# A change to a kernel

A Trainium2 kernel in Tile. Each change is traced through the code before it is run; then its result is given, and at the end why.

## The inputs

From the reference program:

~~~python
D_MODEL = 1024
BATCH = 1
SEQ = 256
DEPTH = 2
RET_HEADS = 4
RET_DK = 64
RET_DV = 128
RET_CHUNK = 128
ROPE_BASE = 10000.0
POOL_GROUPS = 4
POOL_DIM = 128
POOL_WINDOWS = (2, 4, 8, 16)
GDN_HEADS = 4
GDN_DK = 128
GDN_DV = 128
GDN_CONV = 4
GDN_CHUNK = 64
BRANCH_W = 512
N_BRANCH = 3
MOE_GROUPS = 4
MOE_EXPERTS_PER_GROUP = 4
MOE_TOP_K = 2
MOE_HIDDEN = 512
N_EXPERTS = MOE_GROUPS * MOE_EXPERTS_PER_GROUP
DEEPNORM_ALPHA = (2 * DEPTH) ** 0.25
DEEPNORM_BETA = (8 * DEPTH) ** -0.25
LN_EPS = 1e-5
RMS_EPS = 1e-6
IN_SIZES = (RET_HEADS * RET_DK, RET_HEADS * RET_DK, RET_HEADS * RET_DV, RET_HEADS * RET_DV,
            POOL_GROUPS * POOL_DIM,
            GDN_HEADS * GDN_DK, GDN_HEADS * GDN_DK, GDN_HEADS * GDN_DV, GDN_HEADS * GDN_DV,
            GDN_HEADS, GDN_HEADS,
            N_BRANCH * D_MODEL)
IN_COLS = sum(IN_SIZES)
kernel_name = "hybrid_retention_pool_gdn_hiermoe_deepnorm"
~~~

The reference program's inputs, by name, type and shape:

~~~text
x: float32 [1, 256, 1024]
w_in: float32 [2, 1024, 7176]
pool_w: float32 [2, 4, 128, 128]
pool_scale: float32 [2, 512]
conv_w: float32 [2, 4, 1536]
A_log: float32 [2, 4]
dt_bias: float32 [2, 4]
gdn_norm_w: float32 [2, 128]
w_branch: float32 [2, 3, 512, 1024]
w_out: float32 [2, 1024, 1024]
ln1_g: float32 [2, 1024]
ln1_b: float32 [2, 1024]
router_coarse_w: float32 [2, 1024, 4]
router_coarse_b: float32 [2, 4]
router_fine_w: float32 [2, 1024, 16]
router_fine_b: float32 [2, 16]
w_gate: float32 [2, 16, 1024, 512]
w_up: float32 [2, 16, 1024, 512]
w_down: float32 [2, 16, 512, 1024]
ln2_g: float32 [2, 1024]
ln2_b: float32 [2, 1024]
~~~

## The kernel

This version passes the check below. Parts that the changes do not touch are left out, as marked.

~~~python
import math
from contextlib import ExitStack
import numpy as np
import concourse.bass as bass
import concourse.tile as tile
from concourse import mybir
from concourse._compat import with_exitstack
F32 = mybir.dt.float32
F32R = mybir.dt.float32r
I32 = mybir.dt.int32
BF16 = mybir.dt.bfloat16
AF = mybir.ActivationFunctionType
ALU = mybir.AluOpType
AX = mybir.AxisListType
ET = mybir.EngineType
PSUM = bass.MemoryType.PSUM
P = 128
T = 256
D = 1024
# ... lines 20 to 24 left out
SLOTS = 32
NE = 16
BIG = 1e30
COL = {"rqk": 0, "rv": 512, "rg": 1024, "pu": 1536, "gq": 2048, "gk": 2560, "gv": 3072, "gz": 3584,
       "ba": 4096, "gate": 4104}
GROUPS = (0, 2, 1, 3)
# ... lines 31 to 45 left out
def make_consts():
# ... lines 47 to 63 left out
    for w in WINDOWS:
        cnt = np.minimum(t + 1, w)
# ... lines 66 to 84 left out
def trunk(ctx: ExitStack, tc: tile.TileContext, x, w_in, pool_w, pool_scale, conv_w, A_log, dt_bias, gdn_norm_w,
# ... lines 86 to 89 left out
    cpool = ctx.enter_context(tc.tile_pool(name="cpool", bufs=1))
# ... lines 91 to 93 left out
    pg_ = ctx.enter_context(tc.tile_pool(name="pg", bufs=1, space=PSUM))
    uid = [0]
    def mk(shape, tag, dt=F32, bufs=1, pool_=None):
        uid[0] += 1
        return (pool_ or pool).tile(shape, dt, tag=tag, name=f"{tag}_{uid[0]}", bufs=bufs)
    def ps_a():
        return mk([P, 512], "a", bufs=4, pool_=pa)
    turn = [0]
    def ps_t():
        turn[0] += 1
        if turn[0] > 0 and turn[0] % 4 == 0:
            return mk([P, 512], "g", bufs=1, pool_=pg_)
        return mk([P, 512], "t", bufs=3, pool_=pt)
    def ps4():
        return ps_t().rearrange("p (h i) -> p h i", h=4)
    def ps2():
        return ps_t().rearrange("p (h i) -> p h i", h=2)
    def page(tag, dt=F32, bufs=1, n=1024):
        return mk([P, n], tag, dt, bufs)
    def h4(t):
        return t.rearrange("p (h i) -> p h i", h=4)
# ... lines 115 to 117 left out
        if name in dbg:
            nc.gpsimd.dma_start(dbg[name], ap)
    def small(tag, shape, dt=F32, bufs=1):
        return mk(shape, "s_" + tag, dt, bufs)
    xt = cpool.tile([P, 2, D], F32, name="xt")
    cst = cpool.tile([P, DENSE_0], F32, name="cst")
    for b in range(2):
        nc.sync.dma_start(xt[:, b, :], x[0, b * P:(b + 1) * P, :])
        if b == 0:
# ... lines 127 to 132 stand in the diff
            return cst[:, o:o + w]
        if o < DENSE_1:
            return Mb[8][:, o - DENSE_0:o - DENSE_0 + w]
        return Mb[9][:, o - DENSE_1:o - DENSE_1 + w]
    ident, lt, maskd, tri, ones = C("ident"), C("lt"), C("maskd"), C("tri"), C("ones")
    sel8, selr, sel4 = C("sel8"), C("selr"), C("sel4")
    mlev = C("mlev").rearrange("p (l i) -> p l i", l=6)
    iota = C("iota")
    band0 = C("band")[:, 0:1024].rearrange("p (g t) -> p g t", g=4)
    band1 = C("band")[:, 1024:1536].rearrange("p (g t) -> p g t", g=4)
    decay = C("decay").rearrange("p (h t) -> p h t", h=4)
    cosb = C("cos").rearrange("p (b f) -> p b f", b=2)
    sinb = C("sin").rearrange("p (b f) -> p b f", b=2)
# ... lines 146 to 158 left out
    ring = list(R)
    def unit(src, cond=None):
        r = ring.pop(0)
        ring.append(r)
        view = r.rearrange("p (a b) -> p a b", a=src.shape[1])
        if cond is None:
            nc.sync.dma_start(view, src)
        else:
            nc.sync.dma_start(view, src, cond=cond)
        return view
    def rows(ap2):
        return ap2.rearrange("(p k) c -> p k c", p=P)
    def kp(ap2):
        return ap2.rearrange("(k p) c -> p k c", p=P)
    last_pow = [None]
# ... lines 174 to 177 left out
        last_pow[0] = nc.gpsimd.tensor_tensor(r, ve, C("mhalf")[:, 0:n], op=ALU.pow)
        return r
    def layer_norm(b, halves, g_bc, b_bc):
# ... lines 181 to 196 left out
        if b == 0:
            s = slice(512, 1024)
            nc.scalar.activation(xt[:, b, s], halves[1], AF.Identity, bias=nmr, scale=r)
            nc.gpsimd.tensor_mul(xt[:, b, s], xt[:, b, s], g_bc[:, s])
            nc.gpsimd.tensor_add(xt[:, b, s], xt[:, b, s], b_bc[:, s])
    def bcast(t, src, n):
        nc.gpsimd.dma_start(t[:, 0:n], src.to_broadcast([P, n]))
        return t[:, 0:n]
    def transpose_rows(src, b, evac):
        s = src.rearrange("p (c k) -> p k c", k=8)
        for q in range(2):
            p = ps4()
            for j in range(4):
                nc.tensor.transpose(p[:, j, :], s[:, 4 * q + j, :], ident)
            evac(p, slice(4 * q, 4 * q + 4), slice(b * P, (b + 1) * P))
    def split_evac(hi, lo):
        def f(p, ks, ts_):
            nc.scalar.copy(hi[:, ks, ts_], p)
# ... lines 215 to 222 stand in the diff
        return wh, wl
    def mm3(acc, hi, lo, wh, wl, first, last):
        nc.tensor.matmul(acc, hi, wh, start=first, stop=False)
        nc.tensor.matmul(acc, lo, wh, start=False, stop=False)
        nc.tensor.matmul(acc, hi, wl, start=False, stop=last)
    def mh(t):
        return t[:, None, :].to_broadcast([P, 4, P])
    def flat(v):
# ... lines 231 to 238 stand in the diff
            acc = [ps_a(), ps_a()]
            for hf in range(2):
                u = unit(rows(w_in[l])[:, 4 * hf:4 * hf + 4, c0:c0 + 512])
                for q in range(2):
                    wh, wl = split_w(flat(u[:, 2 * q:2 * q + 2, :]))
                    for kk in range(2):
                        k = 4 * hf + 2 * q + kk
                        s = slice(kk * 512, kk * 512 + 512)
                        for b in range(2):
                            mm3(acc[b], xh[:, k, tbs[b]], xl[:, k, tbs[b]], wh[:, s], wl[:, s], k == 0, k == 7)
# ... lines 249 to 255 stand in the diff
                load_prep()
            if ci == 2:
                nc.sync.dma_start(Mb[8][:, 0:DENSE_1 - DENSE_0], consts[:, DENSE_0:DENSE_1])
                nc.sync.dma_start(Mb[9][:, 0:CONST_W - DENSE_1], consts[:, DENSE_1:CONST_W])
            for hp in range(2):
                p = ps2()
                for hh in range(2):
                    h = 2 * hp + hh
                    for b in range(2):
                        nc.tensor.transpose(p[:, hh, tbs[b]], tok[:, b, h * P:(h + 1) * P], ident)
                for hh in range(2):
                    h = 2 * hp + hh
# ... lines 268 to 279 left out
        def sm(tag, shape=None):
# ... lines 281 to 320 left out
        for s, src in ((0, K), (1, Q)):
# ... lines 322 to 330 left out
        for hh in range(2):
# ... lines 332 to 341 left out
        brk, rqs = sm("brk"), sm("rqs")
# ... lines 343 to 350 left out
        pg = ps_t()[:, 0:8]
        nc.tensor.matmul(pg, lt, g.rearrange("p b h -> p (b h)"), start=True, stop=True)
        nc.vector.tensor_copy(gp.rearrange("p b h -> p (b h)"), pg)
        for b in range(2):
            gb = ps4()
# ... lines 356 to 408 left out
        for lev in range(1, 6):
            for b in range(2):
                ul = h4(page("ul", bufs=2, n=512))
# ... lines 412 to 415 left out
                zs = h4(page("zs", bufs=2, n=512))
# ... lines 417 to 440 left out
        for b in range(2):
            po = ps4()
            vn = h4(page("ul", bufs=2, n=512))
            for c in range(2):
# ... lines 445 to 466 left out
                else:
                    last = 64 * c + 63
                    for h in range(4):
                        nc.vector.scalar_tensor_tensor(Sst[:, h, :], Sst[:, h, :], E[:, b, h, last:last + 1],
                                                       p[:, h, :], op0=ALU.mult, op1=ALU.add)
            junk = page("t2", bufs=2, n=512)
            for h in range(4):
                nc.scalar.activation(GO[:, b, h, :], po[:, h, :], AF.Identity, scale=rqs[:, b, h:h + 1])
                nc.scalar.activation(junk[:, 0:P], GO[:, b, h, :], AF.Square, accum_out=oss[:, b, h:h + 1])
        nc.vector.tensor_scalar_mul(oss, oss, 1.0 / P)
        orr = rstd_of(oss.rearrange("p b h -> p (b h)"), 8, RMS_EPS, "orr")
        orr = orr.rearrange("p (b h) -> p b h", b=2)
        dump(f"gdn_o{l}", GO)
        mixed = [None, None]
        def new_y():
            return mk([P, 4, T], "yh", F32R), mk([P, 4, T], "yl", F32R)
        def lift(r, yh, yl):
# ... lines 484 to 490 stand in the diff
                    nc.scalar.activation(gates[b][:, half * 512:half * 512 + 512], acc[b], AF.Sigmoid)
            acc = [[ps_a(), ps_a()], [ps_a(), ps_a()]]
            us = [unit(kp(w_branch[l, r])[:, 2 * hf:2 * hf + 2, :]) for hf in range(2)]
            for half in range(2):
                s = slice(half * 512, half * 512 + 512)
                ws = [split_w(u[:, :, s], 512) for u in us]
                order = [(k, b) for k in range(2) for b in range(2)] + [(k, b) for b in range(2) for k in (2, 3)]
                for k, b in order:
                    wh, wl = ws[k // 2]
                    c = slice(k % 2 * 512, k % 2 * 512 + 512)
                    mm3(acc[b][half], yh[:, k, tbs[b]], yl[:, k, tbs[b]], wh[:, c], wl[:, c], k == 0, k == 3)
                for b in range(2):
                    if first:
                        nc.vector.tensor_tensor(mixed[b][:, s], acc[b][half], gates[b][:, s], op=ALU.mult)
                    else:
                        nc.vector.tensor_tensor(gates[b][:, s], acc[b][half], gates[b][:, s], op=ALU.mult)
                        (nc.gpsimd if r == 0 else nc.vector).tensor_add(mixed[b][:, s], mixed[b][:, s], gates[b][:, s])
        def transpose_y(src, b, yh, yl):
            p = ps4()
            for h in range(4):
                nc.tensor.transpose(p[:, h, :], src[:, h, :], ident)
# ... lines 512 to 518 stand in the diff
        rv = bh4(Mb[7][:, 0:1024])
        for b in range(2):
            nc.scalar.copy(rv[:, b], h4(acc[b]))
        rot = Mb[6][:, 0:1024].rearrange("p (b c) -> p b c", b=2)
        qkT = Mb[6][:, 1024:2048].rearrange("p (j t) -> p j t", j=4)
        for b in range(2):
            src = rtok[:, b, :].rearrange("p (h s f) -> p h s f", h=8, s=2)
            dst = rot[:, b, :].rearrange("p (h s f) -> p h s f", h=8, s=2)
            xc = page("t2", bufs=2, n=512).rearrange("p (h s f) -> p h s f", h=8, s=2)
            xs = page("t2", bufs=2, n=512).rearrange("p (h s f) -> p h s f", h=8, s=2)
            nc.gpsimd.tensor_mul(xc, src, cosb[:, b, None, None, :].to_broadcast([P, 8, 2, 32]))
            nc.gpsimd.tensor_mul(xs, src, sinb[:, b, None, None, :].to_broadcast([P, 8, 2, 32]))
            nc.vector.tensor_sub(dst[:, :, 0, :], xc[:, :, 0, :], xs[:, :, 1, :])
            nc.vector.tensor_add(dst[:, :, 1, :], xs[:, :, 0, :], xc[:, :, 1, :])
            p = ps4()
# ... lines 534 to 538 left out
        for hh in range(2):
# ... lines 540 to 549 left out
        for b in range(2):
# ... lines 551 to 555 left out
            nc.scalar.copy(ro[:, b], p)
# ... lines 557 to 559 left out
        rrs = rstd_of(rmv[:, :, 1], 8, LN_EPS, "rrs")
        acc = proj(COL["rg"])
        sg = bh4(Mb[6][:, 1024:2048])
        for b in range(2):
            nc.scalar.activation(sg[:, b], h4(acc[b]), AF.Silu)
        for b in range(2):
            for h in range(4):
                nc.vector.tensor_scalar(ro[:, b, h, :], ro[:, b, h, :], rmv[:, 4 * b + h, 0:1],
                                        rrs[:, 4 * b + h:4 * b + h + 1], op0=ALU.subtract, op1=ALU.mult)
# ... lines 569 to 575 stand in the diff
        nc.gpsimd.dma_start(pw, pool_w[l].rearrange("g c d -> c g d"))
        pT = sc0
        yh, yl = new_y()
        for q in range(2):
            p = ps2()
            for gg in range(2):
                gi = 2 * q + gg
                gs = slice(gi * P, (gi + 1) * P)
                nc.tensor.matmul(p[:, gg, 0:P], pu[:, 0, gs], band0[:, gi, 0:P], start=True, stop=True)
                nc.tensor.matmul(p[:, gg, P:T], pu[:, 0, gs], band0[:, gi, P:T], start=True, stop=False)
                nc.tensor.matmul(p[:, gg, P:T], pu[:, 1, gs], band1[:, gi, :], start=False, stop=True)
            nc.vector.tensor_copy(pT[:, 2 * q:2 * q + 2, :], p)
            p = ps2()
            for gg in range(2):
                gi = 2 * q + gg
                nc.tensor.matmul(p[:, gg, :], pw[:, gi, :], pT[:, gi, :], start=True, stop=True)
            for gg in range(2):
                gi = 2 * q + gg
# ... lines 594 to 598 left out
        yh, yl = new_y()
        for b in range(2):
            transpose_y(ro[:, b], b, yh, yl)
        lift(0, yh, yl)
        acc = proj(COL["gz"])
        nwb = bcast(sm("row", [P, P]), gdn_norm_w[l:l + 1, :], P)
        nwz = Dm
        for b in range(2):
            nc.scalar.activation(nwz[:, b], h4(acc[b]), AF.Silu)
            nc.gpsimd.tensor_mul(nwz[:, b], nwz[:, b], mh(nwb))
            for h in range(4):
                nc.vector.scalar_tensor_tensor(GO[:, b, h, :], GO[:, b, h, :], orr[:, b, h:h + 1], nwz[:, b, h, :],
                                               op0=ALU.mult, op1=ALU.mult)
        yh, yl = new_y()
        for b in range(2):
            transpose_y(GO[:, b], b, yh, yl)
# ... lines 615 to 626 stand in the diff
            ws = [split_w(u[:, kk, :]) for kk in range(2)]
            order = [(kk, b) for kk in range(2) for b in range(2)] if u4 < 3 else [(kk, b) for b in range(2) for kk in range(2)]
            for kk, b in order:
                k = 2 * u4 + kk
                wh, wl = ws[kk]
                for half in range(2):
                    s = slice(half * 512, half * 512 + 512)
                    mm3(acc[b][half], mxh[:, k, tbs[b]], mxl[:, k, tbs[b]], wh[:, s], wl[:, s], k == 0, k == 7)
        for b in range(2):
            for half in range(2):
                s = slice(half * 512, half * 512 + 512)
                nc.vector.scalar_tensor_tensor(xt[:, b, s], xt[:, b, s], ALPHA, acc[b][half], op0=ALU.mult, op1=ALU.add)
            layer_norm(b, [xt[:, b, 0:512], xt[:, b, 512:1024]], lng, lnb)
        dump(f"x1_{l}", xt)
        wr = small("wsm", [P, 8, 32])
        nc.vector.memset(wr, 0.0)
        nc.gpsimd.dma_start(wr[:, :, 0:4], rows(rc_w[l]))
        nc.gpsimd.dma_start(wr[:, :, 4:20], rows(rf_w[l]))
        rbn, rb = small("rbn", [P, 20]), small("rb", [P, 20])
        nc.gpsimd.dma_start(rbn[:, 0:4], rc_b[l:l + 1, :].to_broadcast([P, 4]))
        nc.gpsimd.dma_start(rbn[:, 4:20], rf_b[l:l + 1, :].to_broadcast([P, 16]))
# ... lines 648 to 654 stand in the diff
            transpose_rows(xt[:, b, :], b, ev32)
        p = ps_t()
        for i in range(2):
            for j in range(4):
                k = 4 * i + j
                nc.tensor.matmul(p[32 * j:32 * j + 32, 0:T], wr[:, k, :], xT[:, k, :],
                                 start=i == 0, stop=i == 1, tile_position=(0, 32 * j))
        part = page("zs", bufs=2, n=512)
        nc.vector.tensor_copy(part[:, 0:T], p[:, 0:T])
        plg = ps_t()[:, 0:40].rearrange("p (b c) -> p b c", b=2)
        for b in range(2):
            routed = nc.tensor.matmul(plg[:, b, :], part[:, tbs[b]], selr, start=True, stop=True)
        lg = small("lg", [P, 2, 20])
        nc.vector.tensor_tensor(lg, plg, rb[:, None, :].to_broadcast([P, 2, 20]), op=ALU.add)
        acc = [[ps_a(), ps_a()], [ps_a(), ps_a()]]
        aid = small("row", [P, P])
        nc.gpsimd.tensor_scalar_mul(aid, ident, ALPHA)
        def start_acc(b, after):
            with tc.issue_after(after.ins):
# ... lines 674 to 685 stand in the diff
        other = lg5[:, :, None, :].to_broadcast([P, 10, 4, 4])
        own = lg5[:, :, :, None].to_broadcast([P, 10, 4, 4])
        ge, gt = (page("ul", bufs=2, n=160).rearrange("p (b x) -> p b x", b=2) for _ in range(2))
        beat = small("beat", [P, 2, 5, 4])
        nc.vector.tensor_tensor(ge.rearrange("p b (g e o) -> p (b g) e o", g=5, e=4), other, own, op=ALU.is_ge)
        nc.vector.tensor_tensor(gt.rearrange("p b (g e o) -> p (b g) e o", g=5, e=4), other, own, op=ALU.is_gt)
        nc.vector.tensor_tensor(ge, ge, C("before")[:, None, :].to_broadcast([P, 2, 80]), op=ALU.mult)
        nc.vector.tensor_tensor(ge, ge, gt, op=ALU.max)
        nc.vector.tensor_reduce(beat.rearrange("p b g e -> p (b g e)"),
                                ge.rearrange("p b (x o) -> p (b x) o", o=4), axis=AX.X, op=ALU.add)
        ohg = small("ohg", [P, 2, 4])
        nc.vector.tensor_scalar(ohg, beat[:, :, 0, :], 0.0, None, op0=ALU.is_equal)
        fine = beat[:, :, 1:5, :]
        og = ohg[:, :, :, None].to_broadcast([P, 2, 4, 4])
        sel = small("sel", [P, 2, 4, 4], BF16)
        for b in range(2):
            nc.vector.scalar_tensor_tensor(sel[:, b].rearrange("p e g -> p g e"), fine[:, b], 1.5, og[:, b],
                                           op0=ALU.is_lt, op1=ALU.mult)
        sel = sel.rearrange("p b e g -> p (b e g)")
        pp = ps_t()[:, 0:48]
        nc.tensor.matmul(pp[:, 0:32], trib, sel, start=True, stop=False)
# ... lines 707 to 734 stand in the diff
        e2, w1 = small("e2", [P, 2]), small("w1", [P, 2])
        for b in range(2):
            nc.vector.scalar_tensor_tensor(oh1[:, b], fine[:, b], 0.0, og[:, b], op0=ALU.is_equal, op1=ALU.mult)
            nc.vector.scalar_tensor_tensor(oh2[:, b], fine[:, b], 1.0, og[:, b], op0=ALU.is_equal, op1=ALU.mult)
        nc.vector.tensor_reduce(mx, lg[:, :, 0:4], axis=AX.X, op=ALU.max)
        nc.vector.tensor_sub(dif, oh2, oh1)
        nc.vector.tensor_sub(ce, lg[:, :, 0:4], b4(mx))
        nc.vector.tensor_mul(dif, dif, lg[:, :, 4:20].rearrange("p b (g e) -> p b g e", g=4))
        nc.scalar.activation(ce, ce, AF.Exp)
        nc.vector.tensor_reduce(e2, dif.rearrange("p b g e -> p b (g e)"), axis=AX.X, op=ALU.add)
        nc.vector.tensor_reduce(pg, ce, axis=AX.X, op=ALU.add)
        nc.scalar.activation(e2, e2, AF.Exp)
        nc.vector.reciprocal(pg, pg)
        nc.vector.tensor_scalar_add(w1, e2, 1.0)
        nc.vector.reciprocal(w1, w1)
        nc.vector.tensor_mul(w1, w1, pg)
        nc.vector.tensor_mul(e2, e2, w1)
        comb = small("comb", [P, 2, 4, 4])
        for b in range(2):
            nc.vector.tensor_scalar_mul(oh1[:, b], oh1[:, b], w1[:, b:b + 1])
        for b in range(2):
            nc.vector.scalar_tensor_tensor(comb[:, b].rearrange("p e g -> p g e"), oh2[:, b], e2[:, b:b + 1], oh1[:, b],
# ... lines 757 to 951 stand in the diff
    for b in range(2):
        nc.sync.dma_start(out[0, b * P:(b + 1) * P, :], xt[:, b, :])
_INS = ["x", "w_in", "pool_w", "pool_scale", "conv_w", "A_log", "dt_bias", "gdn_norm_w", "w_branch", "w_out",
        "ln1_g", "ln1_b", "router_coarse_w", "router_coarse_b", "router_fine_w", "router_fine_b",
        "w_gate", "w_up", "w_down", "ln2_g", "ln2_b"]
_OUTS = [((1, T, D), "float32")]
def kernel(**inputs):
    import concourse.bacc as _bacc
    from concourse.bass_utils import run_bass_kernel_spmd as _run
# ... lines 961 to 963 left out
    for name in _INS + ["consts"]:
        a = np.ascontiguousarray(inputs[name])
        arrays[f"in_{name}_dram"] = a
        args.append(nc.dram_tensor(f"in_{name}_dram", a.shape, mybir.dt.from_np(a.dtype), kind="ExternalInput").ap())
    for i, (shape, dtype) in enumerate(_OUTS):
        dt = mybir.dt.from_np(np.dtype(dtype))
        args.append(nc.dram_tensor(f"out_{i}_dram", shape, dt, kind="ExternalOutput").ap())
# ... lines 971 to 974 left out
~~~

## The check

Each version is built for the chip and then run in the instruction-level simulator with its race detector on. The run must end, and the outputs must be finite and agree with the reference within bounds. A version can fail by a data race, a semaphore race, a deadlock, NaN or inf, wrong values, a read of memory that it has not written, or a refusal by the build. The simulator fills memory that was never written with NaN and refuses most reads of bytes that still belong to an earlier tile. Tile gives a tile its slot at its first write; tiles of one tag take their slots in the order in which the code first writes them, while other ready work may be reordered; a deadlock over slots is found when the kernel is built.

## Change 1, to the kernel above

~~~diff
--- before.py
+++ after.py
@@ -127,6 +127,14 @@
             nc.sync.dma_start(cst[:, 0:FIRST_W], consts[:, 0:FIRST_W])
     R = [mk([P, 2048], f"R{i}") for i in range(5)]
     Mb = [mk([P, 2048], f"M{i}") for i in range(10)]
+    T16 = mk([P, 2048], "T16")
+    toks = [T16[:, 0:1024], T16[:, 1024:2048]]
+    whs, wls = [], []
+    def nxt(slots):
+        slots.append(slots.pop(0))
+        return slots[-1]
+    def slots(dt):
+        return [mk([P, 2048], n, dt) for n in ("X1", "X2", "W0", "W1")]
     def C(name):
         o, w = CONST[name]
         if o < DENSE_0:
@@ -215,8 +223,8 @@
             nc.vector.tensor_sub(lo[:, ks, ts_], p, hi[:, ks, ts_])
         return f
     def split_w(src, n=None):
-        wh = mk([P, 1024], "wh", F32R, 3)
-        wl = mk([P, 1024], "wl", F32R, 2)
+        wh = nxt(whs)
+        wl = nxt(wls)
         h, lo = (wh, wl) if n is None else (w.rearrange("p (k n) -> p k n", n=n) for w in (wh, wl))
         nc.scalar.copy(h, src)
         nc.vector.tensor_sub(lo, src, h)
@@ -231,8 +239,10 @@
         return v.rearrange("p a b -> p (a b)")
     tbs = [slice(0, P), slice(P, T)]
     for l in range(DEPTH):
-        xh = mk([P, 8, T], "xh", F32R)
-        xl = mk([P, 8, T], "xl", F32R)
+        X1, X2, W0, W1 = slots(F32R)
+        whs[:] = [W0[:, 0:1024], W0[:, 1024:2048], mk([P, 1024], "W2", F32R)]
+        wls[:] = [W1[:, 0:1024], W1[:, 1024:2048]]
+        xh, xl = (t.rearrange("p (k t) -> p k t", k=8) for t in (X1, X2))
         for b in range(2):
             transpose_rows(xt[:, b, :], b, split_evac(xh, xl))
         def proj(c0):
@@ -249,7 +259,7 @@
             return acc
         def gdn_conv(which, ci, cv):
             acc = proj(COL[which])
-            tok = page("tok", bufs=2).rearrange("p (b c) -> p b c", b=2)
+            tok = nxt(toks).rearrange("p (b c) -> p b c", b=2)
             for b in range(2):
                 nc.scalar.copy(tok[:, b, :], acc[b])
             if l == 0 and ci == 1:
@@ -484,7 +494,7 @@
             first = mixed[0] is None
             if first:
                 mixed[:] = [page(f"mix{b}") for b in range(2)]
-            gates = [page("tok", bufs=2) for b in range(2)]
+            gates = [nxt(toks) for b in range(2)]
             for half in range(2):
                 acc = proj(COL["gate"] + r * 1024 + half * 512)
                 for b in range(2):
@@ -512,7 +522,7 @@
             nc.scalar.copy(yh[:, :, tbs[b]], p)
             nc.vector.tensor_sub(yl[:, :, tbs[b]], p, yh[:, :, tbs[b]])
         acc = proj(COL["rqk"])
-        rtok = page("tok", bufs=2).rearrange("p (b c) -> p b c", b=2)
+        rtok = nxt(toks).rearrange("p (b c) -> p b c", b=2)
         for b in range(2):
             nc.scalar.copy(rtok[:, b, :], acc[b])
         acc = proj(COL["rv"])
@@ -569,7 +579,7 @@
             nc.gpsimd.tensor_mul(ro[:, b], ro[:, b], sg[:, b])
         dump(f"ret{l}", ro)
         acc = proj(COL["pu"])
-        pu = page("tok", bufs=2).rearrange("p (b c) -> p b c", b=2)
+        pu = nxt(toks).rearrange("p (b c) -> p b c", b=2)
         for b in range(2):
             nc.scalar.copy(pu[:, b, :], acc[b])
         pw = h4(page("t2", bufs=2, n=512))
@@ -615,12 +625,11 @@
         lift(2, yh, yl)
         for b in range(2):
             dump(f"mixed{l}_{b}", mixed[b])
-        mxh = mk([P, 8, T], "xh", F32R)
-        mxl = mk([P, 8, T], "xl", F32R)
+        mxh, mxl = xh, xl
         for b in range(2):
             transpose_rows(mixed[b], b, split_evac(mxh, mxl))
-        lng = bcast(page("tok", bufs=2), ln1_g[l:l + 1, :], D)
-        lnb = bcast(page("tok", bufs=2), ln1_b[l:l + 1, :], D)
+        lng = bcast(nxt(toks), ln1_g[l:l + 1, :], D)
+        lnb = bcast(nxt(toks), ln1_b[l:l + 1, :], D)
         acc = [[ps_a(), ps_a()], [ps_a(), ps_a()]]
         for u4 in range(4):
             u = unit(rows(w_out[l])[:, 2 * u4:2 * u4 + 2, :])
@@ -648,7 +657,8 @@
         for at, g in enumerate(GROUPS):
             nc.gpsimd.tensor_copy(rb[:, at:at + 1], rbn[:, g:g + 1])
             nc.gpsimd.tensor_copy(rb[:, 4 + 4 * at:8 + 4 * at], rbn[:, 4 + 4 * g:8 + 4 * g])
-        xT = mk([P, 8, T], "xh")
+        X1, X2, W0, W1 = slots(F32)
+        xT = X1.rearrange("p (k t) -> p k t", k=8)
         def ev32(p, ks, ts_):
             nc.scalar.copy(xT[:, ks, ts_], p)
         for b in range(2):
@@ -674,12 +684,6 @@
                 for half in range(2):
                     nc.tensor.matmul(acc[b][half], aid, xt[:, b, half * 512:half * 512 + 512], start=True, stop=False)
         start_acc(0, routed)
-        xth = [mk([P, D], "wh", F32R, 3) for b in range(2)]
-        xtl = [mk([P, D], "wl", F32R, 2) for b in range(2)]
-        for b in range(2):
-            nc.scalar.copy(xth[b], xt[:, b, :])
-            with tc.issue_after(last_pow[0].ins):
-                nc.gpsimd.tensor_sub(xtl[b], xt[:, b, :], xth[b])
         def b4(t):
             return t[:, :, None].to_broadcast([P, 2, 4])
         lg5 = lg.rearrange("p b (g e) -> p (b g) e", g=5)
@@ -707,28 +711,36 @@
         nc.tensor.matmul(pp[:, 16:32], onesb, sel[:, 0:16], start=False, stop=True)
         nc.tensor.matmul(pp[:, 32:48], onesb, sel[:, 0:16], start=True, stop=False)
         counted = nc.tensor.matmul(pp[:, 32:48], onesb, sel[:, 16:32], start=False, stop=True)
-        start_acc(1, counted)
         pos = small("pos", [P, 2, 16])
         nc.vector.scalar_tensor_tensor(pos.rearrange("p b e -> p (b e)"), pp[:, 0:32], 1.0, sel, op0=ALU.add, op1=ALU.mult)
-        G = mk([P, 2, NE, SLOTS], "wh", F32R, 3)
-        for b in range(2):
-            nc.vector.tensor_tensor(G[:, b], pos[:, b, :, None].to_broadcast([P, NE, SLOTS]),
-                                    iota[:, None, 0:SLOTS].to_broadcast([P, NE, SLOTS]), op=ALU.is_equal)
+        G2 = page("t2", bufs=2, n=512).rearrange("p (i b e s) -> p i b e s", i=2, b=2, e=4)
+        def quad_slots(q):
+            G = G2[:, q % 2]
+            for b in range(2):
+                nc.vector.tensor_tensor(G[:, b], pos[:, b, 4 * q:4 * q + 4, None].to_broadcast([P, 4, SLOTS]),
+                                        iota[:, None, 0:SLOTS].to_broadcast([P, 4, SLOTS]), op=ALU.is_equal)
+            return [G[:, b].rearrange("p e s -> p (e s)") for b in range(2)]
+        xks = [xt[:, b, :].rearrange("p (c k) -> p k c", k=8) for b in range(2)]
+        xgs = [X1[:, 1024 * i:1024 * i + 1024].rearrange("p (k s) -> p k s", k=8) for i in range(2)]
+        def gather(dst, picks, ks, turns):
+            p = ps_t()
+            width = dst.shape[2]
+            view = p[:, 0:len(ks) * width].rearrange("p (k s) -> p k s", s=width)
+            for i, k in enumerate(ks):
+                for b in range(2):
+                    done = nc.tensor.matmul(view[:, i, :], xks[b][:, k, :], picks[b], start=b == 0, stop=b == 1)
+            if turns % 2:
+                nc.vector.tensor_copy(dst[:, ks[0]:ks[-1] + 1, :], view)
+            else:
+                nc.scalar.copy(dst[:, ks[0]:ks[-1] + 1, :], view)
+            return done
+        Gq = quad_slots(0)
         cnt = small("cnt", [P, 16], I32)
         nc.vector.tensor_copy(cnt, pp[:, 32:48])
-        turn[0] += 1
-        xg = [mk([P, 4, NE * SLOTS], "xl"), mk([P, 4, NE * SLOTS], "xh")]
-        for k in range(8):
-            p = ps_t()
-            for b in range(2):
-                for i, xx in enumerate((xth[b], xtl[b])):
-                    nc.tensor.matmul(p, xx.rearrange("p (c k) -> p k c", k=8)[:, k, :],
-                                     G[:, b].rearrange("p e s -> p (e s)"), start=b + i == 0, stop=b + i == 2)
-            if k % 2:
-                nc.scalar.copy(xg[k // 4][:, k % 4, :], p)
-            else:
-                nc.vector.tensor_copy(xg[k // 4][:, k % 4, :], p)
-        scratch = page("t2", bufs=2, n=128)
+        for i in range(4):
+            done = gather(xgs[0], Gq, [2 * i, 2 * i + 1], i)
+        start_acc(1, done)
+        scratch = page("zs", bufs=2, n=512)[:, 0:128]
         oh1, oh2, dif = (scratch[:, 32 * i:32 * i + 32].rearrange("p (b g e) -> p b g e", b=2, g=4)
                          for i in range(3))
         mx, ce, pg = small("mx", [P, 2]), small("ce", [P, 2, 4]), small("pg", [P, 2])
@@ -757,195 +769,216 @@
                                            op0=ALU.mult, op1=ALU.add)
         comb = comb.rearrange("p b e g -> p b (e g)")
         dump(f"comb{l}", comb)
-        def scatter(gT, ys, halves=(0, 1), last=False):
+        spv = nc.values_load_multi_w_load_instructions(cnt[0:1, :], engines=[ET.SP], min_val=0, max_val=T)[1]
+        dense_ring = list(ring)
+        ring[:] = [Mb[i] for i in (0, 1, 2, 3, 4, 8, 7, 9, 6, 5)] + ring + [W0, W1, X2, T16]
+        held = len(ring)
+        units = []
+        def expert_unit(i):
+            e, j = divmod(i, 6)
+            we_ = GROUPS[e % 4] * 4 + e // 4
+            if j < 4:
+                src = rows((w_up if j % 2 else w_gate)[l, we_])[:, 4 * (j // 2):4 * (j // 2) + 4, :]
+            else:
+                src = kp(w_down[l, we_])[:, 2 * (j - 4):2 * (j - 4) + 2, :]
+            units.append(unit(src, spv[e] > 0 if i >= held else None))
+        def fetch(upto):
+            while len(units) < min(upto, 6 * NE):
+                expert_unit(len(units))
+        hhs = [page("ul", bufs=2, n=512) for _ in range(2)]
+        y = page("mix0")
+        for t in hhs:
+            nc.gpsimd.memset(t, 0.0)
+        nc.gpsimd.memset(y, 0.0)
+        gu = mk([P, 512], "g", bufs=1, pool_=pg_)
+        turn[0] = -100000
+        def weigh(hi, lo, src, w):
+            nc.scalar.activation(hi, src, AF.Identity, scale=w)
+            nc.vector.scalar_tensor_tensor(lo, src, w, hi, op0=ALU.mult, op1=ALU.subtract)
+        def picks(e, base, rep, n):
+            gg = small("wsm", [P, 2, rep, n])
             for b in range(2):
-                for half in halves:
-                    for i, yy in enumerate(ys):
-                        nc.tensor.matmul(acc[b][half], gT[:, tbs[b]], yy[:, half * 512:half * 512 + 512], start=False,
-                                         stop=last and i == 1)
-        gwT = mk([P, 4, T], "tok", F32R, 2)
-        wq = small("wq", [P, 4])
-        flat_G = [G[:, b].rearrange("p e s -> p (e s)").bitcast(F32) for b in range(2)]
-        def slot_rows(after):
-            with tc.issue_after(after.ins):
-                for q in range(4):
-                    p = ps_t()
-                    for b in range(2):
-                        nc.tensor.transpose(p[:, tbs[b]], flat_G[b][:, q * P:(q + 1) * P], ident)
-                    nc.scalar.copy(gwT[:, q, :], p[:, 0:T])
-        def slot_weights(after):
-            p = ps_t()[:, 0:16].rearrange("p (q e) -> p q e", q=4)
-            with tc.issue_after(after.ins):
-                for q in range(4):
-                    for b in range(2):
-                        nc.tensor.matmul(p[:, q, :], flat_G[b][:, q * P:(q + 1) * P], comb[:, b, 4 * q:4 * q + 4],
-                                         start=b == 0, stop=b == 1)
-            w4 = scratch[:, 96:112].rearrange("p (q e) -> p q e", q=4)
-            nc.vector.tensor_tensor(w4, p, C("quad")[:, None, :].to_broadcast([P, 4, 4]), op=ALU.mult)
-            nc.vector.tensor_reduce(wq, w4, axis=AX.X, op=ALU.add)
-        def picks(e, base, tag):
-            gg = page(tag, bufs=2, n=256).rearrange("p (b s) -> p b s", b=2)
-            for b in range(2):
-                nc.vector.tensor_scalar(gg[:, b, :], iota, float(base), pos[:, b, e:e + 1], op0=ALU.add, op1=ALU.is_equal)
-            return gg
-        def widen(gg, wg, wu, ho, split):
-            if split:
-                xo = [mk([P, 8, P], "yh", F32R), mk([P, 8, P], "yl", F32R)]
-            else:
-                xo = [mk([P, 8, P], "yh")]
-            for q in range(2):
-                p = ps4()
-                for j in range(4):
-                    for b in range(2):
-                        nc.tensor.matmul(p[:, j, :], xt[:, b, :].rearrange("p (c k) -> p k c", k=8)[:, 4 * q + j, :],
-                                         gg[:, b, :], start=b == 0, stop=b == 1)
-                nc.scalar.copy(xo[0][:, 4 * q:4 * q + 4, :], p)
-                if split:
-                    nc.vector.tensor_sub(xo[1][:, 4 * q:4 * q + 4, :], p, xo[0][:, 4 * q:4 * q + 4, :])
-            pr = ps_t(), ps_t()
-            for p, w in zip(pr, (wg, wu)):
-                for hf in range(2):
-                    for q in range(2):
-                        if split:
-                            wh, wl = split_w(flat(w[hf][:, 2 * q:2 * q + 2, :]))
-                        for kk in range(2):
-                            k = 4 * hf + 2 * q + kk
-                            s = slice(kk * 512, kk * 512 + 512)
-                            if split:
-                                mm3(p, xo[0][:, k, :], xo[1][:, k, :], wh[:, s], wl[:, s], k == 0, k == 7)
-                            else:
-                                nc.tensor.matmul(p, xo[0][:, k, :], w[hf][:, 2 * q + kk, :], start=k == 0, stop=k == 7)
-            nc.scalar.activation(ho, pr[0], AF.Silu)
-            nc.vector.tensor_mul(ho, ho, pr[1])
-        def narrow(e, gg, wd, ho, split):
-            goT = mk([P, T], "s_wsm", F32R)
+                nc.vector.tensor_scalar(gg[:, b], iota[:, None, 0:n].to_broadcast([P, rep, n]), float(base),
+                                        pos[:, b, e:e + 1], op0=ALU.add, op1=ALU.is_equal)
+            return [gg[:, b, 0, :] for b in range(2)], [gg[:, b].rearrange("p r s -> p (r s)") for b in range(2)]
+        def slot_turn(e, gg, goT):
             wo = small("wo", [P, 1])
             p = ps_t()
             for b in range(2):
-                nc.tensor.transpose(p[:, tbs[b]], gg[:, b, :], ident)
+                nc.tensor.transpose(p[:, tbs[b]], gg[b], ident)
             for b in range(2):
-                nc.tensor.matmul(p[:, T:T + 1], gg[:, b, :], comb[:, b, e:e + 1], start=b == 0, stop=b == 1)
-            nc.scalar.copy(goT, p[:, 0:T])
-            nc.scalar.copy(wo, p[:, T:T + 1])
+                nc.tensor.matmul(p[:, T:T + 1], gg[b], comb[:, b, e:e + 1], start=b == 0, stop=b == 1)
+            nc.vector.tensor_copy(goT, p[:, 0:T])
+            nc.vector.tensor_copy(wo, p[:, T:T + 1])
+            return wo
+        def overflow_64(e, base):
+            u = units[6 * e:6 * e + 6]
+            gg, twice = picks(e, base, 2, 64)
+            buf = page("yh", n=768)
+            xo = buf[:, 0:512].rearrange("p (k s) -> p k s", k=8)
+            hoT = buf[:, 512:768].rearrange("p (k s) -> p k s", k=4)
+            goT = mk([P, 512], "t2", F32R, 2)[:, 0:T]
+            for i in range(2):
+                gather(xo, gg, list(range(4 * i, 4 * i + 4)), i)
+            p = ps_t()
+            for k in range(8):
+                for j in range(2):
+                    nc.tensor.matmul(p[64 * j:64 * j + 64, :], xo[:, k, :], u[j + 2 * (k // 4)][:, k % 4, :],
+                                     start=k == 0, stop=k == 7, tile_position=(0, 64 * j))
+            ho = page("yl", n=512)
+            nc.scalar.activation(ho[64:128, :], p[0:64, :], AF.Silu)
+            nc.vector.tensor_mul(ho[64:128, :], ho[64:128, :], p[64:128, :])
+            wo = slot_turn(e, twice, goT)
+            p = ps_t()
+            for k in range(4):
+                nc.tensor.transpose(p[:, 64 * k:64 * k + 64], ho[64:128, k * P:(k + 1) * P], ident[64:128, 64:128])
+            nc.scalar.copy(hoT, p[:, 0:T].rearrange("p (k s) -> p k s", k=4))
+            p = ps_t()
+            for k in range(4):
+                for j in range(2):
+                    nc.tensor.matmul(p[64 * j:64 * j + 64, :], hoT[:, k, :], u[4 + k // 2][:, k % 2, 512 * j:512 * j + 512],
+                                     start=k == 0, stop=k == 3, tile_position=(0, 64 * j))
+            yo = mk([P, 2, 512], "mix1", F32R)
+            weigh(yo[:, 0, :], yo[:, 1, :], p, wo)
+            for i in range(2):
+                for b in range(2):
+                    for j in range(2):
+                        r = slice(64 * j, 64 * j + 64)
+                        nc.tensor.matmul(acc[b][j], goT[r, tbs[b]], yo[r, i, :], start=False, stop=False)
+        def overflow_128(e, base):
+            u = units[6 * e:6 * e + 6]
+            gg, once = picks(e, base, 1, P)
+            xo = page("yh").rearrange("p (k s) -> p k s", k=8)
+            for i in range(2):
+                gather(xo, gg, list(range(4 * i, 4 * i + 4)), i)
+            pr = ps_t(), ps_t()
+            for j, p in enumerate(pr):
+                for k in range(8):
+                    nc.tensor.matmul(p, xo[:, k, :], u[j + 2 * (k // 4)][:, k % 4, :], start=k == 0, stop=k == 7)
+            ho = page("yl", n=512)
+            nc.scalar.activation(ho, pr[0], AF.Silu)
+            nc.vector.tensor_mul(ho, ho, pr[1])
+            goT = mk([P, 512], "t2", F32R, 2)[:, 0:T]
+            wo = slot_turn(e, once, goT)
             p = ps4()
             for k in range(4):
                 nc.tensor.transpose(p[:, k, :], ho[:, k * P:(k + 1) * P], ident)
-            if split:
-                hoT = [mk([P, 4, P], "zs", F32R, 2), mk([P, 4, P], "ul", F32R, 2)]
-                nc.scalar.copy(hoT[0], p)
-                nc.vector.tensor_sub(hoT[1], p, hoT[0])
-            else:
-                hoT = [h4(page("zs", bufs=2, n=512))]
-                nc.scalar.copy(hoT[0], p)
-            yo = mk([P, D], "yh", F32R), mk([P, D], "yl", F32R)
-            py = ps_t(), ps_t()
-            for k in range(4):
-                wk = wd[k // 2][:, k % 2, :]
-                if split:
-                    wh, wl = split_w(wk)
-                for half in range(2):
-                    s = slice(half * 512, half * 512 + 512)
-                    if split:
-                        mm3(py[half], hoT[0][:, k, :], hoT[1][:, k, :], wh[:, s], wl[:, s], k == 0, k == 3)
-                    else:
-                        nc.tensor.matmul(py[half], hoT[0][:, k, :], wk[:, s], start=k == 0, stop=k == 3)
+            hoT = h4(page("zs", bufs=2, n=512))
+            nc.scalar.copy(hoT, p)
+            hi, lo = mk([P, D], "mix1", F32R), mk([P, D], "yl", F32R)
             for half in range(2):
                 s = slice(half * 512, half * 512 + 512)
-                weigh(yo, py[half], wo, s)
-                scatter(goT, yo, (half,))
-        def weigh(ys, src, w, s):
-            nc.scalar.activation(ys[0][:, s], src, AF.Identity, scale=w)
-            nc.vector.scalar_tensor_tensor(ys[1][:, s], src, w, ys[0][:, s], op0=ALU.mult, op1=ALU.subtract)
-        ring[:] = [Mb[i] for i in (0, 1, 2, 3, 4, 8, 7, 9, 6, 5)] + ring
-        spv = nc.values_load_multi_w_load_instructions(cnt[0:1, :], engines=[ET.SP], min_val=0, max_val=T)[1]
-        def fetch(e):
-            we_ = GROUPS[e % 4] * 4 + e // 4
-            srcs = []
-            for i in range(2):
-                srcs += [rows(w_gate[l, we_])[:, 4 * i:4 * i + 4, :], rows(w_up[l, we_])[:, 4 * i:4 * i + 4, :]]
-            for i in range(2):
-                srcs.append(kp(w_down[l, we_])[:, 2 * i:2 * i + 2, :])
-            us = [unit(src, spv[e] > 0 if 6 * e + i >= len(ring) else None) for i, src in enumerate(srcs)]
-            return us[0:4:2], us[1:4:2], us[4:6]
-        def gate_up(e, half, w, p):
-            es = slice(e * SLOTS, (e + 1) * SLOTS)
-            for k in range(4 * half, 4 * half + 4):
+                p = ps_t()
+                for k in range(4):
+                    nc.tensor.matmul(p, hoT[:, k, :], u[4 + k // 2][:, k % 2, s], start=k == 0, stop=k == 3)
+                weigh(hi[:, s], lo[:, s], p, wo)
+                for yy in (hi, lo):
+                    for b in range(2):
+                        nc.tensor.matmul(acc[b][half], goT[:, tbs[b]], yy[:, s], start=False, stop=False)
+        def gate_up(e):
+            xg = xgs[e // 4 % 2]
+            es = slice(e % 4 * SLOTS, (e % 4 + 1) * SLOTS)
+            p, hh = gu, hhs[e % 2]
+            for k in range(8):
                 for j in range(4):
                     c = (j % 2) * 256
-                    done = nc.tensor.matmul(p[32 * j:32 * j + 32, 0:256], xg[k // 4][:, k % 4, es],
-                                     w[j // 2][half][:, k % 4, c:c + 256], start=k == 0, stop=k == 7,
+                    nc.tensor.matmul(p[32 * j:32 * j + 32, 0:256], xg[:, k, es],
+                                     units[6 * e + j // 2 + 2 * (k // 4)][:, k % 4, c:c + 256], start=k == 0, stop=k == 7,
                                      tile_position=(0, 32 * j))
-            return done
-        def scatter_quad(q, last=False):
-            ys = mk([P, D], "mix1", F32R), mk([P, D], "yl", F32R)
-            for half in range(2):
-                s = slice(half * 512, half * 512 + 512)
-                weigh(ys, y[:, s], wq[:, q:q + 1], s)
-                scatter(gwT[:, q, :], ys, (half,), last)
-        w = fetch(0)
-        gu = mk([P, 512], "g", bufs=1, pool_=pg_).rearrange("p (i c) -> p i c", i=2)
-        turn[0] = -1000
-        p = gu[:, 0]
-        gate_up(0, 0, w, p)
-        for e in range(NE):
-            done = gate_up(e, 1, w, p)
-            if e % 4 == 0:
-                if e:
-                    scatter_quad(e // 4 - 1)
-                y = page("mix0")
-            hh = page("ul", bufs=2, n=512)
             nc.scalar.activation(hh[64:128, 0:256], p[0:64, 0:256], AF.Silu)
             nc.vector.tensor_mul(hh[64:128, 256:512], hh[64:128, 0:256], p[64:128, 0:256])
-            if e == 0:
-                slot_rows(done)
-                slot_weights(done)
-            with tc.issue_after(done.ins):
-                n = nc.values_load(cnt[0:1, e:e + 1], engines=[ET.PE, ET.DVE, ET.Activation], min_val=0, max_val=T,
-                                   skip_runtime_bounds_check_because="a count of tokens, at most T")
-            gg = picks(e, SLOTS, "t2")
-            ho, ho_more = page("mix1", n=512), page("ul", bufs=2, n=512)
-            with tc.If(n > SLOTS):
-                with tc.If(n > SLOTS + P):
-                    widen(picks(e, SLOTS + P, "zs"), w[0], w[1], ho_more, False)
-                widen(gg, w[0], w[1], ho, True)
-            if e + 1 < NE:
-                w_next = fetch(e + 1)
-                p_next = gu[:, (e + 1) % 2]
-                gate_up(e + 1, 0, w_next, p_next)
+        def turned(e):
+            hh = hhs[e % 2]
             p = ps_t()[:, 0:128].rearrange("p (c s) -> p c s", c=2)
             for c in range(2):
                 nc.tensor.transpose(p[:, c, :], hh[64:128, 256 + c * P:256 + (c + 1) * P], ident[64:128, 64:128])
             hT = small("hT", [P, 2, 2, SLOTS])
             nc.vector.tensor_copy(hT, p.rearrange("p c (f s) -> p f c s", f=2))
+            return hT
+        def down(e, hT):
             p = ps_t()
             for k in range(4):
                 for j in range(4):
                     nc.tensor.matmul(p[32 * j:32 * j + 32, 0:256], hT[:, k // 2, k % 2, :],
-                                     w[2][k // 2][:, k % 2, 256 * j:256 * j + 256], start=k == 0, stop=k == 3,
+                                     units[6 * e + 4 + k // 2][:, k % 2, 256 * j:256 * j + 256], start=k == 0, stop=k == 3,
                                      tile_position=(0, 32 * j))
             ys = slice(32 * (e % 4), 32 * (e % 4) + 32)
-            if e % 4 < 3:
-                y4 = page("zs", bufs=2, n=256)
-                nc.scalar.copy(y4, p[:, 0:256])
             for j in range(4):
-                dst, rs = y[ys, 256 * j:256 * j + 256], slice(32 * j, 32 * j + 32)
-                if e % 4 < 3:
-                    nc.gpsimd.tensor_copy(dst, y4[rs, :])
-                elif j % 2:
-                    nc.vector.tensor_copy(dst, p[rs, 0:256])
+                dst, src = y[ys, 256 * j:256 * j + 256], p[32 * j:32 * j + 32, 0:256]
+                if j % 2:
+                    nc.vector.tensor_copy(dst, src)
                 else:
-                    nc.scalar.copy(dst, p[rs, 0:256])
-            with tc.If(n > SLOTS):
-                with tc.If(n > SLOTS + P):
-                    narrow(e, picks(e, SLOTS + P, "zs"), w[2], ho_more, False)
-                narrow(e, gg, w[2], ho, True)
-            if e + 1 < NE:
-                w, p = w_next, p_next
-        scatter_quad(NE // 4 - 1, True)
+                    nc.scalar.copy(dst, src)
+        def slot_rows(G, q):
+            p = ps_t()
+            for b in range(2):
+                nc.tensor.transpose(p[:, tbs[b]], G[b], ident)
+            for b in range(2):
+                nc.tensor.matmul(p[:, T:T + 4], G[b], comb[:, b, 4 * q:4 * q + 4], start=b == 0, stop=b == 1)
+            gT = mk([P, 512], "zs", F32R, 2)[:, 0:T]
+            nc.scalar.copy(gT, p[:, 0:T])
+            wq, w4 = small(("mx", "pg")[q % 2], [P, 1]), small("ce", [P, 4])
+            nc.vector.tensor_tensor(w4, p[:, T:T + 4], C("quad"), op=ALU.mult)
+            nc.vector.tensor_reduce(wq, w4, axis=AX.X, op=ALU.add)
+            return gT, wq
+        def scatter(gT, wq, last=False):
+            hi, lo = mk([P, D], "mix1", F32R), mk([P, D], "yl", F32R)
+            for half in range(2):
+                s = slice(half * 512, half * 512 + 512)
+                weigh(hi[:, s], lo[:, s], y[:, s], wq)
+                for i, yy in enumerate((hi, lo)):
+                    for b in range(2):
+                        nc.tensor.matmul(acc[b][half], gT[:, tbs[b]], yy[:, s], start=False, stop=last and i == 1)
+        fetch(held)
+        ahead = small("brk", [P, 1])
+        nc.scalar.activation(ahead, comb[:, 0, 0:1], AF.Silu)
+        ns = {}
+        rowsq = {}
+        Gs = {0: Gq}
+        for e in range(NE):
+            q = e // 4
+            ns[e] = nc.values_load(cnt[0:1, e:e + 1], engines=[ET.PE, ET.DVE, ET.Activation], min_val=0, max_val=T,
+                                   skip_runtime_bounds_check_because="a count of tokens, at most T")
+            with tc.If(ns[e] > 0):
+                with tc.If(ns[e] > SLOTS) as more:
+                    with tc.If(ns[e] > SLOTS + 64) as most:
+                        overflow_128(e, SLOTS)
+                        gate_up(e)
+                    with most.Else():
+                        overflow_64(e, SLOTS)
+                        gate_up(e)
+                    with tc.If(ns[e] > SLOTS + P):
+                        overflow_64(e, SLOTS + P)
+                        with tc.If(ns[e] > SLOTS + P + 64):
+                            overflow_64(e, SLOTS + P + 64)
+                with more.Else():
+                    gate_up(e)
+            if e:
+                hT = turned(e - 1)
+            if e % 4 == 1 and q < 3:
+                Gs[q + 1] = quad_slots(q + 1)
+            if q < 3:
+                ks = ([], [0, 1], [2, 3, 4], [5, 6, 7])[e % 4]
+                if ks:
+                    gather(xgs[(q + 1) % 2], Gs[q + 1], ks, e)
+            if e % 4 == 2:
+                rowsq[q] = slot_rows(Gs[q], q)
+            if e % 4 == 1 and q:
+                scatter(*rowsq[q - 1])
+            if e:
+                with tc.If(ns[e - 1] > 0):
+                    down(e - 1, hT)
+            fetch(6 * e + 4 + held)
+        hT = turned(NE - 1)
+        with tc.If(ns[NE - 1] > 0):
+            down(NE - 1, hT)
+        scatter(*rowsq[3], True)
         turn[0] = 0
+        gb = ring[0]
         ring[:] = [r for r in ring if any(r is x_ for x_ in R)]
-        lng = bcast(page("tok", bufs=2), ln2_g[l:l + 1, :], D)
-        lnb = bcast(page("yh"), ln2_b[l:l + 1, :], D)
+        lng, lnb = gb[:, 0:1024], gb[:, 1024:2048]
+        nc.sync.dma_start(lng, ln2_g[l:l + 1, :].to_broadcast([P, D]))
+        nc.sync.dma_start(lnb, ln2_b[l:l + 1, :].to_broadcast([P, D]))
         for b in range(2):
             layer_norm(b, acc[b], lng, lnb)
         dump(f"x2_{l}", xt)
~~~

### Trace

1. Hunks in order.
- New persistent F32 tile `T16` [128,2048]; `toks` are its halves; `slots(dt)` makes tags X1, X2, W0, W1 of [128,2048], one buffer each.
- `split_w` rotates views of W0/W2 (hi) and W1 (lo).
- `xh`, `xl` become X1, X2 as F32R.
- `tok`, `gates`, `rtok`, `pu`, `lng`, `lnb` use `nxt(toks)`.
- `mxh, mxl = xh, xl`.
- `slots(F32)` again; `xT` on the new X1.
- `xth`/`xtl` removed.
- `G2` (tag t2), `gather` in fp32 into `xgs` (halves of X1), `start_acc(1, done)` moved, `scratch` to tag zs.
- MoE rewritten: ring of 19, `hhs` (ul), `y` (mix0), `gu` (PSUM tag g), nested `If`/`Else`, `overflow_64`, `overflow_128`, `lng`/`lnb` on `ring[0]`.

2. Space. Per partition the old tags took xh 8, xl 8, wh 12, wl 8, tok 8 KiB = 44 KiB. The new ones take X1, X2, W0, W1, T16 at 8 each plus W2 4 = 44 KiB. `small("wsm", [P,2,rep,n])` is 256 floats, equal to `wr` [8,32]. `yh`, `yl`, `mix1` stay at 4 KiB at most. No growth.

3. Dense part. `ws = [split_w(...) for u in us]` holds two pairs at once; `wls` has two halves and `whs` three views, so both stay distinct. `gates` takes both halves of T16. `pu` is consumed by the band matmuls before the next lift. `mxh` overwrites xh after `lift(2, ...)`, the last `proj`. All are views of one tile, so Tile tracks the reuse.

4. Second `slots(F32)`. New X1 is first written by `ev32`, after the `w_out` matmuls release the old one. W0, W1, X2 are first written by `unit` in `fetch(held)`. `held` = 10+5+4 = 19, and units 0..18 get `cond=None` since `i >= held` is false. Each new tile therefore has an unconditional first write. T16 is unit 18, ordered behind the LN1 reads of `lng`/`lnb`.

5. Ring timing. Unit i overwrites the slot of unit i−19. After trip e, `fetch(6e+23)` overwrites units up to 6e+3.
- e=0: units 19..22 replace 0..3, read by `gate_up(0)` and the overflow already traced.
- e=1: units 23..28 replace 4..9; 4 and 5 were read by `down(0)` just above, 6..9 by `gate_up(1)`.
- e=13: 101 is capped at 96; 95 replaces 76, the down weights of expert 12, read in `down(12)` on this trip.
A skipped fetch (`spv[e] > 0` false) matches skipped `gate_up` and `down`. After 96 pops, `ring[0]` is index 96 mod 19 = 1, Mb[1], which holds unit 77; the LN2 loads wait on `down(12)`.

6. Gathers. `xgs[0]` overwrites X1[:,0:1024] after the router matmuls read `xT`. Four calls of two k fill k 0..7; the view is 256 columns. Each `i` runs start then stop before the next start, so cleared bits do no harm. For quad q+1: e%4 = 1,2,3 write k [0,1], [2,3,4], [5,6,7] (384 columns at most) into the other half, complete before `gate_up(4q+4)`. `G2[:, q%2]` is 256 floats; `quad_slots(2)` at e=5 overwrites Gs[0], last read by `slot_rows` at e=2.

7. Never-written reads. `turned(e-1)` runs unconditionally, and `hhs` is memset; `y` is memset, so skipped experts give finite rows weighted by zero `wq` and zero `gT` rows. `scatter(q-1)` at e=4q+1 reads `y` after `down(4q-1)` (trip 4q) and before `down(4q)` later in that trip. The order holds.

8. Slot counts. Tag t2 has two buffers: `G2` holds one, `goT` takes the other. Tag zs: `scratch` is released after `comb`; `gT(q)` lives from e=4q+2 to 4q+5, leaving one for `hoT` in `overflow_128`; `gT(q+1)` comes at 4q+6. `wq` alternates mx/pg. Tag t has three banks: `overflow_128` holds `pr` (two), and `slot_turn` takes the third. In `overflow_64`, `yh`, `yl`, `mix1`, `wsm` are each one live tile; in `overflow_128` `lo` (yl) follows the last read of `ho`. `hT` is written outside and read in the `If` of the same trip. No cycle appears.

9. PSUM groups. `gate_up` uses four quadrants of `gu`, one group each. `overflow_64` uses partition halves, independent quadrants. In `slot_turn` and `slot_rows` the transposes finish, then a `start` matmul clears bits but not data; fine. `acc[1]` is started by `start_acc(1, done)` before any scatter.

10. Row tiles in `overflow_64`. The last loop: `nc.tensor.matmul(acc[b][j], goT[r, tbs[b]], yo[r, i, :])` with r = 64j. Does one bank get writes from two row tiles? Here acc[b][0] gets rows 0:64 only and acc[b][1] rows 64:128 only, different banks. Neighbouring writers to those banks are full-array matmuls (`start_acc`, `scatter`, `overflow_128`). The transposes from `ho[64:128]` go to a fresh t tile, whose previous owner was released through its readers. The Trainium skill ("PSUM — Partial Sum Buffer") states collisions for row tiles of one tiling mode in one bank; that pattern is absent.

11. Engine pairs on a bank. In `down`, ScalarE and VectorE read different quadrants of `p`; `weigh(..., p, wo)` reads one bank from both, but the VectorE op depends on `hi`. Operand starts: `tensor_mul(ho[64:128], ho[64:128], p[64:128])` has one SBUF input. `down` copies 32 partitions from quadrant j of PSUM to quadrant e%4, now for every e, from engines that may read PSUM.

12. Values in `overflow_64`. `twice` repeats 64 slots, so `goT` rows and `wo` are duplicated on partitions 64..127, matching output half j. Gate is u[0]/u[2], up u[1]/u[3], as `expert_unit` orders them by `j % 2`. Slots 32..95, or 32..159, then 160..223, 224..287 cover every count to 256. Does `pos` start at 1? `pos = (pp + 1.0) * sel` gives zero for unselected tokens, which must not match `iota`; base 32 and thresholds `> SLOTS` are carried over. The definitions of `iota` and `trib` are left out. `overflow_64` is used for n ≤ 96, exactly 32+64 slots.

13. F32R. `goT`, `yo`, `gT`, `hi`, `lo` are F32R tiles written by compute engines and paired with F32R operands. `G2` is now F32, matching `xt` and `comb`. `p[:, T:T+1]` is an fp32 matmul. `xl` and the F32 ring view of X2 are separate tiles of one tag.

14. Control flow. `with most.Else()` directly follows its `If`; `with more.Else()` too. `gate_up` appears in three exclusive branches, writing tiles made outside; `gu` is first written inside a branch and read only there. Bodies use PE, DVE, ACT only, the engines holding `ns[e]`. `ns[e-1]` lives two trips. How the builder places a first write of `gu` across several conditional blocks is not shown, and the Trainium skill does not say.

15. Weighing. No certain fault was found in space, ring, slots, PSUM groups or values. The riskiest new access is the ring overwrite at step 5, closed by `fetch(6 * e + 4 + held)` standing after `down(e - 1, hT)`. Residual risks: the nested branches with `gu`, and half-array writes into `acc`. The forecast is a pass.

Verdict before the run: it passes the check (chance of passing: 62 in 100).

### Result

The version deadlocked.

~~~text
DeadlockException: Deadlock detected!
Tile t2_289_2573 (needed by I-2525, BassTileConditionalBlock from kernel.py::942) is waiting for a slot of tag 't2' of pool 'pool' (bufs=2); only 1 of that tag's slots is held (by t2_264_2288), but this control-flow block can't start until as many are free as its body uses.
Tile s_row_1441_12337 (needed by I-12338, InstTensorScalarPtr from kernel.py::681) is waiting for a slot of tag 's_row' of pool 'pool' (bufs=1); all of that tag's slots are held by s_row_1392_11866.
If the tiles on a line above must be live at the same time, raise bufs= for their tag or give some of them another tag.
  line 1004, in kernel: with tile.TileContext(nc) as tc:
~~~

## Trying a fix

Counting `mk` calls from `G2` (`t2_264`) makes `t2_289` the `goT` of `overflow_128` at e=0. `G2` lives until the last `slot_rows`. The outer `If` body creates four `goT` tiles of tag t2, in `overflow_128`, the `Else` and two nested overflows, so it evidently reserves both slots before starting. One is held, and `G2` cannot be released before later trips. Moving `G2` to t2 set this off. `s_row_1441` and its holder `s_row_1392` are likely layer 1's `aid` and early-loaded `nwb`, whose readers wait behind the stuck block. `G2` needs a home outside t2. Tag W2 (1024 floats) is idle after `w_out`. Tag zs would not serve `goT`: `gT` holds one slot across blocks, while `hoT` is the body's only zs tile.

~~~diff
--- before.py
+++ after.py
@@ -714,5 +714,5 @@
         pos = small("pos", [P, 2, 16])
         nc.vector.scalar_tensor_tensor(pos.rearrange("p b e -> p (b e)"), pp[:, 0:32], 1.0, sel, op0=ALU.add, op1=ALU.mult)
-        G2 = page("t2", bufs=2, n=512).rearrange("p (i b e s) -> p i b e s", i=2, b=2, e=4)
+        G2 = page("W2", n=512).rearrange("p (i b e s) -> p i b e s", i=2, b=2, e=4)
         def quad_slots(q):
             G = G2[:, q % 2]
~~~

With `G2` in W2, no t2 tile stays live across an expert block, so both slots can be reserved. W2 keeps its 4 KiB and one buffer: `G2` follows the last `w_out` split, and the next layer's W2 follows the last slot transposes, so no cycle or growth arises. Remaining risks are faults hidden until now: `gu` first written inside nested branches, other reserved tags such as the three t banks, and the half-array matmuls of `overflow_64`. Chance of passing: 62 in 100.

The patched version passed the check.

The run confirms that taking `G2` off tag t2 ends the deadlock; the `s_row` line is gone too, which fits a follow-on. It does not show how the builder counts a body's slots, and the patched version was not run on a chip. The patch cures the fault and gives up no part of the change. "Moving `G2` to t2 set this off" is half of it: the change also moved `goT` there from `s_wsm`.

## Why change 1 failed

The rule is in the message: a control-flow block cannot start "until as many are free as its body uses". Here one free `t2` slot at entry was not enough for a body that makes four `goT` tiles, though two of them stand in exclusive branches.

The wait could not end by itself. The quad-2 `gather` reads `G2` into a PSUM tile of tag t, which the code first writes after the t tiles of the waiting block, and tiles of one tag take their slots in that order, so this read of `G2` stays behind the block.

Before the change, `goT` sat on `s_wsm`, `gg` took its t2 slot outside the `If`, and `G` had tag wh, so no body allocated t2.

On a chip. The build stops while the instructions are being ordered, so no program exists and nothing reaches a chip.

The trace in hindsight. Step 8 went wrong: "Tag t2 has two buffers: `G2` holds one, `goT` takes the other", closed with "No cycle appears". It counted tiles live at once, as in straight-line code, and assumed without checking that a tile made inside an `If` needs its slot only at its first write. Step 14 looked at tiles made outside the branches but never counted, per tag, those made inside against slots free at entry. Step 15's "No certain fault" in slots follows from this. The ring arithmetic of step 5 recounts correctly (95 replaces 76; 96 mod 19 = 1, unit 77). The residual risks named, the first write of `gu` inside branches and the half-array writes into `acc`, stand unchanged in the patched version, which passed the check; on a chip they are not run.

To carry over. When a change allocates tiles of a tag inside a `tc.If`, count, as the safe count, all allocations in the whole body, nested and exclusive branches included, up to the tag's `bufs`, and check the slots free at entry. A body that makes more tiles than `bufs` can still start when all of the tag's slots are free: the patched body makes four `t2` tiles on two slots. A tile of that tag that lives across the block can keep the block from starting even when the inner tiles never overlap.
